# A change to a kernel

A Trainium2 kernel in raw Bass. Each change is traced through the code before it is run; then its result is given, and at the end why.

## The inputs

From the reference program:

~~~python
D_MODEL = 1024
BATCH = 1
SEQ = 512
DEPTH = 2
GRID_W = 64
CTX_LEN = 256
EPS = 1e-6
F32 = jnp.float32
N_EVEN = (DEPTH + 1) // 2
N_ODD = DEPTH // 2
SSD_HEADS = 16
SSD_HEAD_DIM = 64
SSD_INNER = SSD_HEADS * SSD_HEAD_DIM
SSD_GROUPS = 2
SSD_R = SSD_HEADS // SSD_GROUPS
SSD_STATE = 128
SSD_BC = SSD_GROUPS * SSD_STATE
SSD_CHUNK = 128
DT_MIN = 1e-3
DT_MAX = 1e-1
MLSTM_HEADS = 4
MLSTM_QK_DIM = 128
MLSTM_V_DIM = 256
MLSTM_QK = MLSTM_HEADS * MLSTM_QK_DIM
MLSTM_INNER = MLSTM_HEADS * MLSTM_V_DIM
MLSTM_CHUNK = 128
CONV_K = 3
CONV_CH = SSD_INNER + 2 * SSD_BC + 2 * MLSTM_QK
CONV_SPLITS = (SSD_INNER, SSD_BC, SSD_BC, MLSTM_QK, MLSTM_QK)
EVEN_SPLITS = (CONV_CH, SSD_INNER, MLSTM_INNER, MLSTM_INNER, 2 * SSD_HEADS, 2 * MLSTM_HEADS, 2 * MLSTM_HEADS)
EVEN_PROJ = sum(EVEN_SPLITS)
EVEN_MIX = SSD_INNER + MLSTM_INNER
ATT_HEAD_DIM = 64
SWA_HEADS = 8
SWA_KV_HEADS = 2
DENSE_HEADS = 8
DENSE_KV_HEADS = 2
WINDOW = 128
BLOCK = 128
ROPE_THETA = 10000.0
N_GROUPS = 4
~~~

The reference program's inputs, by name, type and shape:

~~~text
x: float32 [1, 512, 1024]
c: float32 [1, 1024]
ctx: float32 [1, 256, 1024]
c_ctx: float32 [1024]
ada_w: float32 [2, 1024, 6144]
ada_b: float32 [2, 6144]
norm1_w: float32 [2, 1024]
norm2_w: float32 [2, 1024]
ev_w_in: float32 [1, 1024, 5680]
ev_conv_w: float32 [1, 3, 2560]
ev_conv_b: float32 [1, 2560]
ev_dt_bias: float32 [1, 2, 16]
ev_a_log: float32 [1, 2, 16]
ev_d_skip: float32 [1, 16]
ev_ssd_norm_w: float32 [1, 1024]
ev_ig_bias: float32 [1, 2, 4]
ev_fg_bias: float32 [1, 2, 4]
ev_mlstm_norm_w: float32 [1, 1024]
ev_w_out: float32 [1, 2048, 1024]
od_w_in: float32 [1, 1024, 1536]
od_sink: float32 [1, 8]
od_q_norm_w: float32 [1, 64]
od_k_norm_w: float32 [1, 64]
od_w_out: float32 [1, 1024, 1024]
moe_w_group: float32 [2, 1024, 4]
moe_w_expert: float32 [2, 1024, 16]
moe_w_gate: float32 [2, 4, 4, 1024, 256]
moe_w_up: float32 [2, 4, 4, 1024, 256]
moe_w_down: float32 [2, 4, 4, 256, 1024]
final_norm_w: float32 [1024]
~~~

## The kernel

This version passes the check below. Parts that the changes do not touch are left out, as marked.

~~~python
from contextlib import ExitStack
import numpy as np
import concourse.bass as bass
from concourse import mybir
from concourse.alu_op_type import AluOpType as ALU
F32 = mybir.dt.float32
BF16 = mybir.dt.bfloat16
I32 = mybir.dt.int32
ACT = mybir.ActivationFunctionType
AX = mybir.AxisListType
P = 128
D = 1024
# ... lines 13 to 16 left out
NT = TOK // P
CT = CTX // P
EPS = 1e-6
BANK = 512
# ... lines 21 to 50 left out
class Kit:
# ... lines 52 to 66 left out
        left = [(n, s) for n, s in zip(self.names, self.sems) if s not in done]
        self.names, self.sems = [n for n, _s in left], [s for _n, s in left]
        self.nc.clear_and_free_semaphores(done)
    def dram(self, name, shape, dt=F32):
        return self.nc.dram_tensor(name, shape, dt).ap()
    def keep(self, name, shape, dt=F32):
        return self.stack.enter_context(self.nc.sbuf_tensor(name, shape, dt))
def phase_front(kit):
    nc, A, consts, aT = kit.nc, kit.A, kit.consts, kit.aT
    with ExitStack() as st:
        sb = lambda n, s, d=F32: st.enter_context(nc.sbuf_tensor(f"fr_{n}", s, d))
        ps = lambda n, s: st.enter_context(nc.psum_tensor(f"fr_{n}", s, F32))
        crow, csil = sb("crow", [16, P]), sb("csil", [16, P])
        prow = sb("prow", [NCOL, P])
        bias, row = sb("bias", [P, BANK]), sb("row", [P, BANK])
        w = [kit.room[:, k * ADA_W:(k + 1) * ADA_W] for k in range(KD - 1)] + [kit.xzo[:, 0:2, :].rearrange("p t d -> p (t d)")]
        x, xn, junk = kit.yacc[:, 0:NT, :], kit.hacc[:, 0:NT, :], sb("junk", [P, D])
        ss, rs = sb("ss", [P, NT]), sb("rs", [P, NT])
        ps_c, ps_m, ps_p = ps("ps_c", [P, BANK]), ps("ps_m", [P, BANK]), ps("ps_p", [P, BANK])
        ps_x = [ps(f"ps_x{j}", [P, KD, P]) for j in range(2)]
        S = lambda n: kit.sem("fr_" + n)
        c_loaded, consts_loaded, bias_cleared, bias_loaded, rows_loaded, ccol_clear = (
            S(n) for n in ("c_loaded", "consts_loaded", "bias_cleared", "bias_loaded", "rows_loaded", "ccol_clear"))
        w_loaded, x_loaded = [S(f"w_loaded{k}") for k in range(KD)], [S(f"x_loaded{T}") for T in range(NT)]
        silu_done, c_turned, ccol_ready, mod_ready, row_ready, p_turned, pcol_ready, m_turned, mcol_ready, scaled = (
            S(n) for n in ("silu_done", "c_turned", "ccol_ready", "mod_ready", "row_ready", "p_turned", "pcol_ready", "m_turned", "mcol_ready", "scaled"))
# ... lines 93 to 99 stand in the diff
                v = A[name]
                src = v.rearrange("a (k p) -> (a k) p", p=P) if cond == 0 else v.rearrange("(k p) -> k p", p=P)
                sp.dma_start(crow[8 * cond:8 * cond + 8, :], src).then_inc(c_loaded, 16)
            sp.dma_start(consts[:, :], A["consts"]).then_inc(consts_loaded, 16)
            for T in range(NT):
                src = A["ctx"][0][T * P:(T + 1) * P, :] if T < CT else A["x"][0][(T - CT) * P:(T - CT + 1) * P, :]
                sp.dma_start(x[:, T, :], src).then_inc(x_loaded[T], 16)
            for k in range(KD):
                sp.dma_start(w[k][:, :], A["ada_w"][0][k * P:(k + 1) * P, 0:ADA_W]).then_inc(w_loaded[k], 16)
            kit.load_first(sp)
        @block.gpsimd
        def _(pool):
            nc.gpsimd.memset(bias[:, :], 0.0).then_inc(bias_cleared, 1)
            nc.gpsimd.memset(kit.ccol[:, :, :], 0.0).then_inc(ccol_clear, 1)
            kit.clear_first(nc)
        @block.scalar
        def _(act):
            act.wait_ge(bias_cleared, 1)
            for j in range(4):
                act.dma_start(bias[32 * j:32 * j + 2, :], A["ada_b"][0, j * BANK:(j + 1) * BANK].partition_broadcast(2)).then_inc(bias_loaded, 16)
            loads = [(prow[COL_W:COL_W + 3 * NCH, :], A["ev_conv_w"][0].rearrange("t (c p) -> (t c) p", p=P)),
                     (prow[COL_B:COL_B + NCH, :], A["ev_conv_b"][0].rearrange("(c p) -> c p", p=P)),
                     (prow[COL_N1:COL_N1 + 16, :], A["norm1_w"].rearrange("l (k p) -> (l k) p", p=P)),
                     (prow[COL_SSD:COL_SSD + 8, :], A["ev_ssd_norm_w"][0].rearrange("(k p) -> k p", p=P)),
                     (prow[COL_ML:COL_ML + 8, :], A["ev_mlstm_norm_w"][0].rearrange("(k p) -> k p", p=P))]
            for dst, src in loads:
# ... lines 126 to 254 left out
def begin_in_even(kit, scope):
    w_in = kit.A["ev_w_in"][0].rearrange("(k p) n -> p k n", p=P)
    kit.w_tail = scope.enter_context(kit.nc.sbuf_tensor("ie_w_tail", [P, KD, TAILW], F32))
    kit.w_conv = [scope.enter_context(kit.nc.sbuf_tensor(f"ie_w_conv{h}", [P, KD, 2 * P], F32)) for h in range(2)]
    kit.tail_clear, kit.tail_loaded = kit.sem("ie_tail_clear"), kit.sem("ie_tail_loaded")
    kit.w_loaded = [kit.sem(f"ie_w_loaded{h}") for h in range(2)]
# ... lines 261 to 268 left out
    kit.clear_first, kit.load_first = clear_first, load_first
def phase_in_even(kit):
# ... lines 271 to 285 left out
    with ExitStack() as st:
        sb = lambda n, s, d=F32: st.enter_context(nc.sbuf_tensor(f"ie_{n}", s, d))
# ... lines 288 to 303 left out
        pu = [st.enter_context(nc.psum_tensor(f"ie_pu{t}", [P, 2 * BANK], F32)) for t in range(2)]
        px = [st.enter_context(nc.psum_tensor(f"ie_px{t}", [P, NT // 3, 4, P], F32)) for t in range(2)]
# ... lines 306 to 330 left out
        kit.z_stored = z_stored = [S(f"z_stored{s}") for s in range(4)]
# ... lines 332 to 351 left out
        def gates(dve, V, ch):
# ... lines 353 to 400 left out
            ch(SCAN(g["mf"][:, :], g["lf"][:, :], g["i"][:, :], 0.0, ALU.add, ALU.max))
            cr = slice(CTX - 1, None, -1)
            lr = slice(TOK - 1, CTX - 1, -1)
            ch(SCAN(g["mb"][:, cr], g["lf"][:, cr], g["i"][:, cr], 0.0, ALU.add, ALU.max))
            ch(SCAN(g["mb"][:, lr], g["lf"][:, lr], g["i"][:, lr], g["mb"][:, 0:1], ALU.add, ALU.max))
            pick(g["mm"][:, :], g["mf"][:, :], g["mb"][:, :], fwd8, bwd8)
            ch(V.memset(gc["min"][:, :], 0.0))
            ch(V.memset(gc["min2"][:, :], 0.0))
            ch(V.tensor_copy(gc["min"][:, 1:NT], g["mf"][:, P - 1:TOK - P:P]))
            ch(V.tensor_copy(gc["min2"][:, 0:1], g["mb"][:, P:P + 1]))
            ch(V.tensor_copy(gc["min2"][:, CT:NT - 1], g["mb"][:, CTX + P:TOK:P]))
            ch(V.tensor_copy(gc["min2"][:, NT - 1:NT], g["mb"][:, 0:1]))
            pick(gc["min"][:, :], gc["min"][:, :], gc["min2"][:, :], fwd8, bwd8)
            ch(TT(g["M"][:, :], g["mm"][:, :], g["b"][:, :], ALU.subtract))
            ch(TT(g["g"][:, :], g["i"][:, :], g["b"][:, :], ALU.subtract))
            pick(gc["end"][:, :], g["M"][:, P - 1:TOK:P], g["M"][:, 0:TOK:P], fwd8, bwd8)
            yield
            ch(TT(chunks(r["f"]), sc["tot"][:, :].unsqueeze(2).to_broadcast([NDT, NT, P]), chunks(r["ac"]), ALU.subtract))
            ch(TT(chunks(g["bf"]), gc["min"][:, :].unsqueeze(2).to_broadcast([NML, NT, P]), chunks(g["M"]), ALU.subtract))
            ch(TT(chunks(g["bb"]), chunks(g["g"]), gc["end"][:, :].unsqueeze(2).to_broadcast([NML, NT, P]), ALU.subtract))
            ch(TT(gc["end2"][:, :], gc["min"][:, :], gc["end"][:, :], ALU.subtract))
            dve.sem_inc(act_needs, 1)
            yield
            V.tensor_copy(packS[0:NDT, :], r["dt"][:, :])
            V.tensor_copy(packS[32:32 + NDT, :], r["ac"][:, :])
            V.tensor_copy(packM[0:NML, :], g["g"][:, :])
            dve.wait_ge(act_gave, 6)
# ... lines 428 to 434 stand in the diff
                     (gc["ib"][:, :], A["ev_ig_bias"].rearrange("a d h -> (a d h)")), (gc["fb"][:, :], A["ev_fg_bias"].rearrange("a d h -> (a d h)"))]
            for dst, src in small:
                sp.dma_start(dst, src.rearrange("(n o) -> n o", o=1)).then_inc(small_loaded, 16)
            for h in range(2):
                sp.dma_start(w_zvo[h][:, :, :], w_in[:, :, CONV_CH + h * BANK:CONV_CH + (h + 1) * BANK]).then_inc(z_loaded[h], 16)
            sp.wait_ge(zeros_ready, 1)
            for p in range(2, PAIRS):
                i, h = p // 2, p % 2
                sp.wait_ge(u_ready, 2 * p - 2)
                sp.dma_start(w_conv[h][:, :, :], w_in[:, :, p * HALF:(p + 1) * HALF]).then_inc(w_loaded[h], 16)
                for q in range(4):
                    sp.dma_start(y_rows[:, LEAST + (i - 1) * SHARE:LEAST + i * SHARE, 4 * h + q, :], zeros[:, :].unsqueeze(1).to_broadcast([P, SHARE, BANK // 4])).then_inc(y_cleared, 16)
            def load_ada(n):
                u, k = ADA_ORDER[n // KD] + 1, n % KD
                cols = u % (ADA_UNITS // DEPTH) * ADA_W
                sp.dma_start(ada_w[n % 3], A["ada_w"][u * DEPTH // ADA_UNITS][k * P:(k + 1) * P, cols:cols + ADA_W]).then_inc(ada_loaded[n % 3], 16)
            def load_z(b):
                sp.wait_ge(z_done, (b - 1) * NT)
                sp.dma_start(w_zvo[b % 2][:, :, :], w_in[:, :, CONV_CH + b * BANK:CONV_CH + (b + 1) * BANK]).then_inc(z_loaded[b % 2], 16)
            for h in range(2):
                sp.wait_ge(u_ready, NCH - 2 + 2 * h)
                load_ada(h)
            sp.wait_ge(feat_ready, NCH)
            load_ada(2)
            bias_view = A["ada_b"].rearrange("l n -> (l n)").rearrange("(u j x) -> j u x", j=4, x=BANK)
            for h in range(2):
# ... lines 461 to 480 left out
            for s in range(4):
                sp.wait_ge(z_stored[s], Z_V * 16)
# ... lines 483 to 576 left out
        def _(pool):
# ... lines 578 to 603 left out
            for m in range(GROUPS):
                b, T, s = m // NT, m % NT, m % 4
                pool.wait_ge(z_taken[s], m // 4 + 2)
                pool.dma_start(kit.zvo[T * P:(T + 1) * P, b * BANK:(b + 1) * BANK], stage[s][:, :]).then_inc(z_stored[s], 16)
                if 2 <= m < GROUPS - 2:
                    pool.wait_ge(z_stored[(m - 2) % 4], (m - 2) // 4 * 16 + 16)
# ... lines 610 to 733 left out
    after = kit.room5[:, 2 * (NT + 1) * D:RING * SLOT]
    kit.room, kit.beside = after[:, 0:20 * TOK], after[:, 20 * TOK:20 * TOK + 2 * BANK]
# ... lines 736 to 742 left out
    kit.rc_tiles = {n: [part(*shape) for _d in range(2)] for n, shape in (
        ("bcq", (12, P)), ("xb", (SSD_HEADS * SSD_P + SSD_GROUPS * SSD_STATE,)), ("kt", (ML_HEADS, ML_QK)), ("v1", (ML_HEADS, ML_V + 1)),
        ("mt", (SSD_HEADS, P)), ("pt", (ML_HEADS, P)), ("qw", (ML_HEADS, P)))}
    kit.rc_loaded = {n: [kit.sem(f"rc_{n}_loaded{d}") for d in range(2)] for n in kit.rc_tiles}
# ... lines 747 to 756 left out
def phase_recurrent(kit):
# ... lines 758 to 762 left out
    STEPS = [(d, i if d == 0 else turn - i) for a, b, turn in ((0, CT, CT - 1), (CT, NT, NT + CT - 1)) for i in range(a, b) for d in range(2)]
    NS = len(STEPS)
    KEEP = NS - 2
    visited = [T in [t for _d, t in STEPS[:n]] for n, (_, T) in enumerate(STEPS)]
    seconds = [n for n in range(NS) if visited[n]]
    LATE = seconds[-2:]
    with ExitStack() as st:
        sb = lambda n, s: st.enter_context(nc.sbuf_tensor(f"rc_{n}", s, F32))
        two = lambda n, s: [sb(f"{n}{d}", s) for d in range(2)]
        ps = lambda n, s: st.enter_context(nc.psum_tensor(f"rc_{n}", s, F32))
        bcq, xb, kt, v1, mt, pt, qw = (kit.rc_tiles[n] for n in ("bcq", "xb", "kt", "v1", "mt", "pt", "qw"))
        neg = sb("neg", [P, NT, NML])
        xdt, xde, kw = two("xdt", [P, SSD_HEADS, SSD_P]), two("xde", [P, SSD_HEADS, SSD_P]), two("kw", [P, ML_HEADS, ML_QK])
        yo, ho = two("yo", [P, HD]), two("ho", [P, MV])
        hst, hcd = two("hst", [P, SSD_HEADS, SSD_P]), two("hcd", [P, SSD_HEADS, SSD_P])
        cst = two("cst", [P, ML_HEADS, NV1])
        cdb, sdb = sb("cdb", [P, NDT, NT]), sb("sdb", [P, NML, NT])
        den, rec = two("den", [P, ML_HEADS]), two("rec", [P, ML_HEADS])
        ps_a, ps_n, ps_s = ps("ps_a", [P, HD]), ps("ps_n", [P, ML_HEADS, BANK]), ps("ps_s", [P, 2 * BANK])
        across = lambda a, n: ps_s[:, a:a + n * P].rearrange("p (g l) -> p g l", l=P)
        qk, cb, cbm = across(0, ML_HEADS), across(BANK, SSD_GROUPS), across(BANK + SSD_GROUPS * P, SSD_GROUPS)
        S = lambda n: kit.sem("rc_" + n)
        SS = lambda n: [S(f"{n}{d}") for d in range(2)]
        bcq_loaded, kt_loaded, pt_loaded, qw_loaded, mt_loaded, xb_loaded, v1_loaded = (
            kit.rc_loaded[n] for n in ("bcq", "kt", "pt", "qw", "mt", "xb", "v1"))
        decays_loaded, ones_ready, neg_ready = S("decays_loaded"), S("ones_ready"), S("neg_ready")
        scores_ready, yoff_ready, num_ready, ydiag_ready, hloc_ready, cloc_ready = (
            S(n) for n in ("scores_ready", "yoff_ready", "num_ready", "ydiag_ready", "hloc_ready", "cloc_ready"))
        relu_done, exp_ready, pexp_ready, ho_ready = (S(n) for n in ("relu_done", "exp_ready", "pexp_ready", "ho_ready"))
        xdt_ready, xde_ready, kw_ready, qw_ready, hcd_ready, y_added, h_added = (
            S(n) for n in ("xdt_ready", "xde_ready", "kw_ready", "qw_ready", "hcd_ready", "y_added", "h_added"))
        y_last, kit.wr_loaded = S("y_last"), S("wr_loaded")
        first_skip, first_gated, first_squared, first_mean, first_root = (
            S(n) for n in ("first_skip", "first_gated", "first_squared", "first_mean", "first_root"))
        kit.first_loaded = first_loaded = S("first_loaded")
        FIRST_Y, FIRST_H = kit.yacc[:, 0, :], kit.hacc[:, 0, :]
# ... lines 799 to 805 stand in the diff
            return ho[n % 2][:, :] if visited[n] else kit.hacc[:, STEPS[n][1], :]
        def added(n, late):
            return len([m for m in seconds if m <= n and (m not in LATE or late)])
        @block.sync
        def _(sp):
            def load(n):
                d, T = STEPS[n]
                rows = slice(T * P, (T + 1) * P)
                def ask(dst, src, loaded):
                    sp.dma_start(dst, src).then_inc(loaded[d], 16)
                sp.wait_ge(scores_ready, n - 1)
                if n >= 4:
                    sp.wait_ge(yoff_ready, n - 3)
                    sp.wait_ge(qw_ready, n - 3)
                ask(bcq[d][:, :, :], feat_v[:, :, rows], bcq_loaded)
                if n >= 4:
                    sp.wait_ge(num_ready, n - 1)
                ask(qw[d][:, :, :], kit.w_rows[4 * d:4 * d + 4, rows].partition_broadcast(P), qw_loaded)
                sp.wait_ge(num_ready, n - 1)
                ask(pt[d][:, :, :], kit.M_rows[4 * d:4 * d + 4, rows].partition_broadcast(P), pt_loaded)
                sp.wait_ge(ydiag_ready, n - 1)
                ask(mt[d][:, :, :], kit.ac_rows[16 * d:16 * d + 16, rows].partition_broadcast(P), mt_loaded)
                sp.wait_ge(hloc_ready, n - 1)
                ask(xb[d][:, :], kit.tokc[rows, 0:HD + 256], xb_loaded)
                if n < KEEP:
                    sp.wait_ge(kw_ready, n - 1)
                    ask(kt[d][:, :, :].rearrange("p h k -> p (h k)"), kit.tokc[rows, 2048:CONV_CH], kt_loaded)
# ... lines 833 to 836 left out
            for n in range(2, NS):
                load(n)
                if n == 4:
                    for s in range(4):
                        sp.wait_ge(kit.z_stored[s], 3 * NT * D // BANK // 4 * 16)
# ... lines 842 to 851 left out
        def _(pool):
# ... lines 853 to 855 left out
            last.then_inc(ones_ready, 1)
            def weigh_q(n):
                d, T = STEPS[n]
                pool.wait_ge(qw_loaded[d], n // 2 * 16)
                pool.wait_ge(bcq_loaded[d], n // 2 * 16 + 16)
                G.tensor_tensor(qw[d][:, :, :], qw[d][:, :, :], bcq[d][:, 4:8, :], ALU.mult).then_inc(qw_ready, 1)
            def weigh_x(n):
                d, T = STEPS[n]
                xs = xb[d][:, 0:HD].rearrange("p (h x) -> p h x", x=SSD_P)
                col = lambda c: kit.tokS[:, T, c + 16 * d:c + 16 * d + 16].unsqueeze(2).to_broadcast([P, SSD_HEADS, SSD_P])
                pool.wait_ge(xb_loaded[d], n // 2 * 16 + 16)
                if n >= 2:
                    pool.wait_ge(ydiag_ready, n - 1)
                G.tensor_tensor(xdt[d][:, :, :], xs, col(0), ALU.mult).then_inc(xdt_ready, 1)
                if n < KEEP:
                    if n >= 2:
                        pool.wait_ge(hloc_ready, n - 1)
                    G.tensor_tensor(xde[d][:, :, :], xs, col(96), ALU.mult).then_inc(xde_ready, 1)
            def weigh_k(n):
                d, T = STEPS[n]
                pool.wait_ge(kt_loaded[d], n // 2 * 16 + 16)
                if n >= 2:
                    pool.wait_ge(cloc_ready, n - 1)
                G.tensor_tensor(kw[d][:, :, :], kt[d][:, :, :], kit.tokM[:, T, 64 + 4 * d:68 + 4 * d].unsqueeze(2).to_broadcast([P, ML_HEADS, ML_QK]),
                                ALU.mult).then_inc(kw_ready, 1)
            def decay(n):
# ... lines 882 to 887 stand in the diff
            def add_up(n):
                d, T = STEPS[n]
                if n not in LATE:
                    pool.wait_ge(yo_ready, n + 1)
                    G.tensor_tensor(kit.yacc[:, T, :], kit.yacc[:, T, :], yo[d][:, :], ALU.add).then_inc(y_added, 1)
                pool.wait_ge(ho_ready, n + 1)
                G.tensor_tensor(kit.hacc[:, T, :], kit.hacc[:, T, :], ho[d][:, :], ALU.add).then_inc(h_added, 1)
            def add_skip():
                heads = kit.xs[:, :].rearrange("p (h x) -> p h x", x=SSD_P)
                pool.wait_ge(first_loaded, 64)
                G.tensor_tensor(heads, heads, kit.dsk[:, :].unsqueeze(2).to_broadcast([P, SSD_HEADS, SSD_P]), ALU.mult).then_inc(first_skip, 1)
                pool.wait_ge(first_skip, 1)
                pool.wait_ge(y_added, added(LAST_TO_0, False))
                G.tensor_tensor(FIRST_Y, FIRST_Y, kit.xs[:, :], ALU.add).then_inc(first_skip, 1)
            weigh_x(0)
            weigh_k(0)
            kit.retire("ie_", kit.z_stored)
            for n in range(NS):
                if 2 <= n < KEEP:
                    decay(n)
                if n + 1 < NS:
                    if n + 1 >= 2:
                        weigh_q(n + 1)
                    weigh_x(n + 1)
                    if n + 1 < KEEP:
                        weigh_k(n + 1)
                if n and visited[n - 1]:
                    add_up(n - 1)
# ... lines 916 to 921 stand in the diff
            ACTV(neg[:, :, :], kit.tokM[:, :, 0:NML], ACT.Copy, scale=-1.0).then_inc(neg_ready, 1)
            def decays_m(n):
                d, T = STEPS[n]
                act.wait_ge(pt_loaded[d], n // 2 * 16 + 16)
                if n == 0:
                    act.wait_ge(neg_ready, 1)
                for h in range(ML_HEADS):
                    last = ACTV(pt[d][:, h, :], pt[d][:, h, :], ACT.Relu, bias=neg[:, T, 4 * d + h:4 * d + h + 1])
                last.then_inc(relu_done, 1)
                act.wait_ge(relu_done, 2 * n + 1)
                ACTV(pt[d][:, :, :], pt[d][:, :, :], ACT.Exp, scale=-1.0).then_inc(pexp_ready, 1)
            def clamp_s(n):
                d, T = STEPS[n]
                act.wait_ge(mt_loaded[d], n // 2 * 16 + 16)
                for h in range(SSD_HEADS):
                    last = ACTV(mt[d][:, h, :], mt[d][:, h, :], ACT.Relu, scale=-1.0, bias=kit.tokS[:, T, 32 + 16 * d + h:33 + 16 * d + h])
                last.then_inc(relu_done, 1)
            def decays_s(n):
                d = n % 2
                act.wait_ge(relu_done, 2 * n + 2)
                ACTV(mt[d][:, :, :], mt[d][:, :, :], ACT.Exp, scale=-1.0).then_inc(exp_ready, 1)
            def give(n):
                d = n % 2
                act.wait_ge(rec_ready, n + 1)
                if visited[n] and n - 2 in seconds:
                    act.wait_ge(h_added, added(n - 2, True))
                for h in range(ML_HEADS):
# ... lines 949 to 959 left out
            for n in range(NS):
                if n + 1 < NS:
# ... lines 962 to 964 left out
                if n + 1 < NS:
                    decays_s(n + 1)
                if n == 7:
                    act.wait_ge(h_added, added(LAST_TO_0, True))
# ... lines 969 to 976 left out
        def _(pe):
# ... lines 978 to 989 left out
            def step(n):
# ... lines 991 to 1025 left out
                if n + 1 < NS:
# ... lines 1027 to 1040 left out
            for n in range(NS):
                step(n)
        @block.vector
        def _(dve):
# ... lines 1045 to 1061 left out
                dve.wait_ge(cbm_ready, 2 * n + 1)
                for g in range(SSD_GROUPS):
                    part = mt[d][:, g * QUARTER:(g + 1) * QUARTER, :]
                    TT(part, part, cbm[:, g:g + 1, :].to_broadcast([P, QUARTER, P]), ALU.mult).then_inc(mt_ready, 1)
            def take_yoff(n):
                d, T = STEPS[n]
                dve.wait_ge(yoff_ready, n - 1)
                if visited[n] and n - 2 in seconds:
                    dve.wait_ge(y_added, added(n - 2, n - 2 in LATE))
                TT(heads(y_place(n)), heads(ps_a[:, :]), kit.tokS[:, T, 64 + 16 * d:80 + 16 * d].unsqueeze(2).to_broadcast([P, SSD_HEADS, SSD_P]),
                   ALU.mult).then_inc(yoff_taken, 1)
            def invert(n):
                d, T = STEPS[n]
                dve.wait_ge(num_ready, n + 1)
                TT(den[d][:, :], ps_n[:, :, ML_V], kit.tokM[:, T, 96 + 4 * d:100 + 4 * d], ALU.max).then_inc(den_ready, 1)
                dve.wait_ge(den_ready, 2 * n + 1)
                STT(den[d][:, :], ps_n[:, :, ML_V], -1.0, den[d][:, :], ALU.mult, ALU.max).then_inc(den_ready, 1)
                dve.wait_ge(den_ready, 2 * n + 2)
                V.reciprocal(rec[d][:, :], den[d][:, :]).then_inc(rec_ready, 1)
            def take_ydiag(n):
                dve.wait_ge(ydiag_ready, n + 1)
                if n < 2:
                    V.tensor_copy(y_place(n), ps_a[:, :]).then_inc(yo_ready, 1)
                else:
                    dve.wait_ge(yoff_taken, n - 1)
                    TT(y_place(n), y_place(n), ps_a[:, :], ALU.add).then_inc(yo_ready, 1)
# ... lines 1088 to 1093 stand in the diff
                    dve.wait_ge(hcd_ready, n - 1)
                    TT(hst[d][:, :, :], hcd[d][:, :, :], heads(ps_a[:, :]), ALU.add).then_inc(h_ready, 1)
            def keep_c(n):
                d, T = STEPS[n]
                dve.wait_ge(cloc_ready, n + 1)
                if n < 2:
                    last = V.tensor_copy(cst[d][:, :, :], ps_n[:, :, 0:NV1])
                else:
                    if n == 2:
                        dve.wait_ge(decays_loaded, 32)
                    for h in range(ML_HEADS):
                        last = STT(cst[d][:, h, :], cst[d][:, h, :], sdb[:, 4 * d + h, T:T + 1], ps_n[:, h, 0:NV1], ALU.mult, ALU.add)
                last.then_inc(c_ready, 1)
            mask_scores(0)
            mask_m(0)
            for n in range(NS):
                d, T = STEPS[n]
                if n >= 2:
                    take_yoff(n)
                mask_s(n)
                invert(n)
                if n == NS - 1:
                    dve.wait_ge(first_root, 1)
                    for row, groups, at in ((FIRST_Y, SSD_GROUPS, 0), (FIRST_H, ML_HEADS, SSD_GROUPS)):
                        w = HD // groups
                        for g in range(groups):
                            V.tensor_scalar(row[:, g * w:(g + 1) * w], row[:, g * w:(g + 1) * w], kit.ors[:, at + g:at + g + 1], None, ALU.mult)
                take_ydiag(n)
                if n + 1 < NS:
# ... lines 1123 to 1142 left out
def phase_out(kit, layer, sources, w_out, K, h_out):
# ... lines 1144 to 1153 left out
    with ExitStack() as st:
        sb = lambda n, s, d=F32: st.enter_context(nc.sbuf_tensor(f"po{layer}_{n}", s, d))
        ps = lambda n, s: st.enter_context(nc.psum_tensor(f"po{layer}_{n}", s, F32))
# ... lines 1157 to 1164 left out
        junk2 = kit.hacc[:, NT, :] if even else junk
        ss, rs = sb("ss", [P, 8]), sb("rs", [P, 8])
        s2, r2 = sb("s2", [P, 2]), sb("r2", [P, count])
        wr, wr_loaded = kit.wr, kit.wr_loaded
        NV = 1 + 2 * len(sources)
        NSRC = len(sources)
        vec = kit.tokS[0:NV * KD, 0, :] if even else sb("vec", [NV * KD, P])
        small = kit.tokM[:, :, :].rearrange("p t c -> p (t c)") if even else sb("small", [P, 5 * P])
        piece = lambda a, *shape: small[:, a:a + int(np.prod(shape))].rearrange("p (a b) -> p a b", b=shape[1])
        vcol, part, shift = piece(0, NV, KD), piece(40, NSRC, 20), piece(80, NSRC, 20)
        prod, wrs = piece(120, KD, 20), [piece(280 + 160 * s, KD, 20) for s in range(NSRC)]
        if even:
            xs, zo, dsk = kit.xs, kit.zo, kit.dsk
        ps_t = ps("ps_t", [P, 2 * KD, P])
        ps_y = ps("ps_y", [P, D])
        ps_r = ps("ps_r", [P, BANK])
        S = lambda n: kit.sem(f"po{layer}_" + n)
        w_loaded, w_act, w_dve = [S(f"w_loaded{q}") for q in range(K // PIECE)], S("w_act"), S("w_dve")
        gate_loaded, mod_loaded, s2_ready = ([S(f"{n}{s}") for s in range(len(sources))] for n in ("gate_loaded", "mod_loaded", "s2_ready"))
        in_loaded, in_free, h_loaded = S("in_loaded"), S("in_free"), [S(f"h_loaded{j}") for j in range(2)]
        skip_ready, yg_ready, squared, ss_ready, rs_half, rs_ready, mix_ready = (
            S(n) for n in ("skip_ready", "yg_ready", "squared", "ss_ready", "rs_half", "rs_ready", "mix_ready"))
        turned, yT_act, yT_dve, y_ready, gated, h_ready, sq_ready, r2_half, r2_ready, tm_ready, t_ready = (
            S(n) for n in ("turned", "yT_act", "yT_dve", "y_ready", "gated", "h_ready", "sq_ready", "r2_half", "r2_ready", "tm_ready", "t_ready"))
        h_stored, t_stored = ([S(f"{n}{j}") for j in range(2)] for n in ("h_stored", "t_stored"))
        kit.t_stored = t_stored
        t_turned, tT_ready, logits_done, logits_out = S("t_turned"), S("tT_ready"), S("logits_done"), S("logits_out")
# ... lines 1192 to 1198 stand in the diff
            else:
                eng.wait_ge(in_loaded, (n - 1) * 48)
        yrow = lambda n: kit.yacc[:, tiles[n][3], :]
        hrow = lambda n: kit.hacc[:, tiles[n][3], :]
        @block.sync
        def _(sp):
            if even:
                w_view = w_out.rearrange("(k p) n -> p k n", p=P)
            def load_in(n):
                T = tiles[n][3]
                rows_T = slice(T * P, (T + 1) * P)
                if even:
                    sp.wait_ge(in_free, n)
                    sp.dma_start(xs[:, :], kit.tokc[rows_T, 0:D]).then_inc(in_loaded, 16)
                    sp.dma_start(zo[:, 0, :], kit.zvo[rows_T, 0:D]).then_inc(in_loaded, 16)
                    sp.dma_start(zo[:, 1, :], kit.zvo[rows_T, 2 * D:3 * D]).then_inc(in_loaded, 16)
            def load_h(n):
                src, t, s, T = tiles[n]
                if n >= 2:
                    sp.wait_ge(h_stored[n % 2], n // 2 * 16)
                    sp.wait_ge(tm_ready, n - 1)
                    sp.wait_ge(t_turned, n - 1)
                sp.dma_start(h[n % 2][:, :], src[t * P:(t + 1) * P, :]).then_inc(h_loaded[n % 2], 16)
            def early_rows(n):
                sp.wait_ge(t_stored[n % 2], n // 2 * 16 + 16)
                load_early(kit, sp, layer, n)
# ... lines 1225 to 1564 left out
        self.before = {q: order[i - RING] if i >= RING else None for i, q in enumerate(order)}
# ... lines 1566 to 1601 left out
def route_stage(kit, layer, tile0, N, st, ps_one, ps_two):
# ... lines 1603 to 1605 left out
    sb = lambda n, s, d=F32: st.enter_context(nc.sbuf_tensor(f"rt{layer}_{n}", s, d))
# ... lines 1607 to 1633 left out
    kit.planned, kit.weighed = planned, weighed
# ... lines 1635 to 1798 left out
    kit.wgu = [kit.slot[s][:, 0:GU].rearrange("p (c k f) -> p c k f", c=2, k=KD) for s in range(RING)]
    kit.wd = [kit.slot[s][:, GU:GU + FF // P * D].rearrange("p (k d) -> p k d", d=D) for s in range(RING)]
    kit.wgu_loaded, kit.wd_loaded = ([kit.sem(f"ex{layer}_{n}{j}") for j in range(RING)] for n in ("wgu_loaded", "wd_loaded"))
    kit.w_views = [A[n][layer].rearrange("g e (p k) f -> (g e) p k f", p=P) for n in ("moe_w_gate", "moe_w_up", "moe_w_down")]
# ... lines 1803 to 1809 left out
    kit.load_c, kit.load_gu, kit.load_d = load_c, load_gu, load_d
# ... lines 1811 to 1816 left out
def begin_experts(kit, layer, scope):
    nc = kit.nc
    kit.xg = [scope.enter_context(nc.sbuf_tensor(f"ex{layer}_xg{j}", [P, D], F32)) for j in range(2)]
    kit.x_loaded = [kit.sem(f"ex{layer}_x_loaded{j}") for j in range(2)]
    def gather_pass(pool, c):
        pool.indirect_dma_start(out=kit.xg[c % 2][:, :], out_offset=None, in_=kit.t,
                                in_offset=bass.IndirectOffsetOnAxis(ap=kit.slots_in[:, c:c + 1], axis=0)).then_inc(kit.x_loaded[c % 2], 16)
    kit.gather_pass = gather_pass
def phase_experts(kit, layer, tile0, N):
    nc, A, consts = kit.nc, kit.A, kit.consts
    places = PLACES[layer]
    NP = places.passes
    WHOLE = places.whole
    WB = NP % 2
    times, slot, nth = places.times, places.slot, places.nth
    held = [len([c for c in range(NP) if c % 2 == s]) for s in range(2)]
    with ExitStack() as st:
        sb = lambda n, s, d=F32: st.enter_context(nc.sbuf_tensor(f"ex{layer}_{n}", s, d))
        ps = lambda n, s: st.enter_context(nc.psum_tensor(f"ex{layer}_{n}", s, F32))
        two = lambda n, s, d=F32: [sb(f"{n}{j}", s, d) for j in range(2)]
        wgu, wd, xg = kit.wgu, kit.wd, kit.xg
        xT, hid, hT, y = two("xT", [P, KD, P]), two("hid", [P, FF]), two("hT", [P, FF // P, P]), two("y", [P, D])
        idx, root = sb("idx", [P, 1], I32), sb("root", [P, 1])
        ps_gu = [ps(f"ps_gu{j}", [P, 2, FF]) for j in range(2)]
        ps_h, ps_x, ps_d = ps("ps_h", [P, 2, FF]), ps("ps_x", [P, KD, P]), ps("ps_d", [P, D])
        S = lambda n: kit.sem(f"ex{layer}_" + n)
        passed, whole_free = S("passed"), S("whole_free")
        route = route_stage(kit, layer, tile0, N, st, ps_d[:, 0:BANK], ps_d[:, BANK:D])
# ... lines 1845 to 1851 stand in the diff
        @block.sync
        def _(sp):
            route["sync"](sp)
            for i, (q, part) in enumerate(places.loads):
                e = sp.value_load(kit.plan[0:1, q:q + 1], min_val=0, max_val=NEXP - 1)
                if part == 0:
                    sp.wait_ge(gu_ready, places.last[places.before[q]] + 1)
                    kit.load_gu(sp, e, slot[q])
                else:
                    sp.wait_ge(d_ready, places.last[places.before[q]] + 1)
                    kit.load_d(sp, e, slot[q])
            sp.wait_ge(d_ready, places.ends[WHOLE] + 1)
            sp.sem_inc(whole_free, 1)
            n = chunks(sp)
            with sp.Fori(0, n) as i:
                e = sp.value_load(kit.plan[0:1, bass.ds(i + NEXP, 1)], min_val=0, max_val=NEXP - 1)
                sp.wait_ge(whole_free, i + 1)
                kit.load_gu(sp, e, WHOLE)
                kit.load_d(sp, e, WHOLE)
            wait_alone(sp, wgu_loaded[WHOLE], n * 32 + times[WHOLE] * 32, passed)
            sp.sem_inc(wgu_loaded[WHOLE], 32)
            if layer == 0:
                for s in kit.odd_slots:
                    sp.wait_ge(d_ready, places.ends[s] + 1)
                kit.load_odd(sp)
            else:
# ... lines 1878 to 1992 left out
        def _(act):
# ... lines 1994 to 2000 left out
            def give(c, s, stored):
                act.wait_ge(d_ready, c + 1)
                if layer == 0:
                    if stored is not None:
                        act.wait_ge(y_stored[s], stored)
# ... lines 2006 to 2029 left out
        def _(dve):
# ... lines 2031 to 2041 left out
            def give(c, s, stored):
                dve.wait_ge(d_ready, c + 1)
                if stored is not None:
                    dve.wait_ge(y_stored[s], stored)
# ... lines 2046 to 2068 left out
def begin_final(kit, scope):
    nc, A = kit.nc, kit.A
    sb = lambda n, s: scope.enter_context(nc.sbuf_tensor(f"fn_{n}", s, F32))
    kit.fx, kit.fgate, kit.fw = sb("x", [P, NT - CT, D]), sb("gate", [P, D]), sb("w", [P, D])
    over = kit.room5[:, 2 * SLOT:4 * SLOT].rearrange("p (a t d) -> p a t d", a=3, d=D)
    kit.fya, kit.fyb, kit.fxn = over[:, 0, :, :], over[:, 1, :, :], over[:, 2, :, :]
    kit.fx_loaded, kit.frow_loaded = kit.sem("fn_x_loaded"), kit.sem("fn_row_loaded")
    kit.fya_loaded, kit.fyb_loaded = ([kit.sem(f"fn_{n}{t}") for t in range(NT - CT)] for n in ("ya_loaded", "yb_loaded"))
# ... lines 2077 to 2085 left out
    kit.load_final_row, kit.load_final, kit.gather_final = load_first, load_rows, gather_rows
def last_stage(kit, st):
# ... lines 2088 to 2090 left out
    sb = lambda n, s: st.enter_context(nc.sbuf_tensor(f"fn_{n}", s, F32))
# ... lines 2092 to 2095 left out
    summed, h_ready, squared, mean_ready, rs_ready, xn_ready, stored, warm = (
        S(n) for n in ("summed", "h_ready", "squared", "mean_ready", "rs_ready", "xn_ready", "stored", "warm"))
# ... lines 2098 to 2133 left out
    def sync(sp):
        for t in range(N):
            sp.wait_ge(xn_ready, t + 1)
            sp.dma_start(kit.out[0][t * P:(t + 1) * P, :], xn[:, t, :]).then_inc(stored, 16)
        sp.wait_ge(stored, 16 * N)
    kit.final = {"scalar": scalar, "vector": vector, "sync": sync}
# ... lines 2140 to 2152 left out
def begin_in_odd(kit, scope):
    nc, A = kit.nc, kit.A
    sb = lambda n, s: scope.enter_context(nc.sbuf_tensor(f"io_{n}", s, F32))
    kit.od_w = kit.room5[:, 2 * SLOT:4 * SLOT].rearrange("p (k n) -> p k n", n=QKV)
    kit.odd_slots = (2, 3)
    kit.wn_row, kit.rope = sb("wn_row", [P, 2, HD]), sb("rope", [P, NT - CT, NROPE])
    kit.cya, kit.cyb = [sb("ya0", [P, D])], [sb("yb0", [P, D])]
    kit.cx, kit.cgate = [sb(f"x{j}", [P, D]) for j in range(3)], [sb(f"gate{s}", [P, D]) for s in range(2)]
    S = lambda n: kit.sem("io_" + n)
    kit.od_loaded, kit.small_loaded, kit.gate_loaded = [S(f"od_loaded{c}") for c in range(3)], S("small_loaded"), S("gate_loaded")
    kit.cx_loaded, kit.cy_loaded = ([S(f"{n}{j}") for j in range(3)] for n in ("cx_loaded", "cy_loaded"))
# ... lines 2164 to 2184 left out
    kit.load_odd_small, kit.load_odd_later, kit.gather_odd = load_small, load_later, gather_rows
    kit.load_odd = load_first
def phase_in_odd(kit):
# ... lines 2188 to 2190 left out
    with ExitStack() as st:
        sb = lambda n, s, d=F32: st.enter_context(nc.sbuf_tensor(f"io_{n}", s, d))
        ps = lambda n, s: st.enter_context(nc.psum_tensor(f"io_{n}", s, F32))
        for n, tiles in (("ya", kit.cya), ("yb", kit.cyb)):
            tiles.extend(sb(f"{n}{j}", [P, D]) for j in range(1, RING))
        ya, yb = kit.cya, kit.cyb
        xn = yb
        wn = sb("wn", [P, NR, HD])
        junk = kit.odd_spare[:, 0:D]
        aT = [sb(f"aT{j}", [P, KD, P]) for j in range(2)]
        css, crs = sb("css", [P, RING, 2]), sb("crs", [P, RING])
        sq, t1, t2 = sb("sq", [P, NR, HD]), sb("t1", [P, 2, NR, HD // 2]), sb("t2", [P, 2, NR, HD // 2])
        t3, t4 = sb("t3", [P, 2, NR, HD // 2]), sb("t4", [P, 2, NR, HD // 2])
        qrot = sb("qrot", [P, 2, 4, P])
        ss, rs = sb("ss", [P, 2, NR]), sb("rs", [P, NR])
        ps_x = ps("ps_x", [P, KD, P])
        ps_w = [ps(f"ps_w{c}", [P, BANK]) for c in range(3)]
        ps_q = ps("ps_q", [P, 2 * 4, P])
        ps_k = ps("ps_k", [P, 2, P])
        S = lambda n: kit.sem("io_" + n)
        y_loaded, x_loaded, w_loaded = kit.cy_loaded, kit.cx_loaded, kit.od_loaded
        wn_ready = S("wn_ready")
        h_stored = [S(f"h_stored{n}") for n in range(NT)]
        first_scaled, summed, h_ready, sq_ready, rc_half, rc_ready, xn_ready, turned, act_out, dve_out = (
            S(n) for n in ("first_scaled", "summed", "h_ready", "sq_ready", "rc_half", "rc_ready", "xn_ready", "turned", "act_out", "dve_out"))
        done = [S(f"done{c}") for c in range(3)]
        taken = [S(f"taken{c}") for c in range(3)]
        r_half, rs_ready, turned_ready, q_turned, k_turned, q_taken, k_taken = (
            S(n) for n in ("r_half", "rs_ready", "turned_ready", "q_turned", "k_turned", "q_taken", "k_taken"))
# ... lines 2220 to 2226 stand in the diff
            kit.load_odd_later(sp)
            for n in range(NT):
                rows_T = slice(n * P, (n + 1) * P)
                if n >= RING:
                    sp.wait_ge(xn_ready, n - RING + 1)
                    if n - RING >= CT:
                        sp.wait_ge(h_stored[n - RING], 16)
                    sp.dma_start(x[n % RING][:, :], kit.h_mid[rows_T, :]).then_inc(x_loaded[n % RING], 16)
        @block.gpsimd
        def _(pool):
            def gather(n):
                j = n % RING
                if n >= RING:
                    pool.wait_ge(turned, n - RING + 1)
                    pool.wait_ge(summed, (n - RING + 1) * 2)
                kit.gather_odd(pool, n)
            for n in range(1, RING):
                gather(n)
            pool.wait_ge(kit.small_loaded, 48)
            for j, heads in enumerate((slice(0, HEADS), slice(HEADS, NR))):
                nc.gpsimd.tensor_copy(wn[:, heads, :], wn_row[:, j, :].unsqueeze(1).to_broadcast([P, heads.stop - heads.start, HD])).then_inc(wn_ready, 1)
            for n in range(NT):
                if n >= CT:
                    pool.wait_ge(h_ready, n + 1)
                    pool.dma_start(kit.h_next[n * P:(n + 1) * P, :], x[n % RING][:, :]).then_inc(h_stored[n], 16)
                if n + RING < NT:
# ... lines 2253 to 2451 left out
def phase_attention(kit):
# ... lines 2453 to 2464 left out
    with ExitStack() as st:
        sb = lambda n, s, d=F32: st.enter_context(nc.sbuf_tensor(f"at_{n}", s, d))
        ps = lambda n, s: st.enter_context(nc.psum_tensor(f"at_{n}", s, F32))
        zero, inner, outer = kit.odd_spare[:, 0:TOK], kit.odd_spare[:, TOK:TOK + 5 * P], kit.odd_spare[:, TOK + 5 * P:TOK + 9 * P]
        sc = [[kit.od_spare[:, (r * 2 + u) * TOK:(r * 2 + u + 1) * TOK] for u in range(2)] for r in range(RING)]
        pT = [[sb(f"pT{b}{u}", [P, NT, 4, P]) for u in range(2)] for b in range(2)]
        sel = sb("sel", [8, 4, 2, HD])
        sink, sink8 = sb("sink", [P, 8]), sb("sink8", [P, 8])
        mx, neg, rsum, snk, es, rec = (kit.cya[0][:, BANK + 16 * n:BANK + 16 * n + 16].rearrange("p (b h) -> p b h", h=8) for n in range(6))
        rec_t, rec_b = kit.cyb[0][0:8, 0:P], kit.cya[0][:, 0:BANK]
        ps_s = [ps(f"ps_s{u}", [P, 2 * BANK]) for u in range(2)]
        ps_t = [ps(f"ps_t{b}", [P, BANK]) for b in range(3)]
        ps_o = ps("ps_o", [P, BANK])
        S = lambda n: kit.sem("at_" + n)
        sink_loaded, masks_ready, sel_ready, s_ready, largest, neg_ready, p_ready, snk_ready, es_ready = (
            S(n) for n in ("sink_loaded", "masks_ready", "sel_ready", "s_ready", "largest", "neg_ready", "p_ready", "snk_ready", "es_ready"))
        t_ready, t_act, t_dve, rec_ready, o_ready, o_taken, chain_v = (
            S(n) for n in ("t_ready", "t_act", "t_dve", "rec_ready", "o_ready", "o_taken", "chain_v"))
        uses, counts = [], {"act": 0, "dve": 0}
        def use(engine, what):
            counts[engine] += 1
            uses.append((engine, counts[engine], what))
        for g in range(NG):
            for u in range(2):
                use("act", ("t", g, u, 0))
                use("dve", ("t", g, u, 1))
            if g >= 4 and g % 4 == 1:
                use("dve", ("rec", g // 4 - 1))
            if g >= 4 and g % 4 == 2:
                use("act", ("spread", g // 4 - 1))
        use("dve", ("rec", NB - 1))
# ... lines 2496 to 2502 stand in the diff
            w_view = A["od_w_out"][0].rearrange("(a u j x) n -> a j u x n", u=2, j=KD // 2, x=HD)
            for k in range(KD):
                for u in range(2):
                    sp.dma_start(kit.ow[k][u * HD:(u + 1) * HD, :], w_view[k // 4, k % 4, u]).then_inc(kit.ow_loaded[k], 16)
            load_router(kit, sp, 1)
        @block.gpsimd
        def _(pool):
            kit.retire("ex0_")
            G = nc.gpsimd
            G.memset(zero[:, :], 0.0)
            G.memset(inner[:, :], 0.0)
            G.memset(outer[:, :], 0.0).then_inc(masks_ready, 1)
            pool.wait_ge(masks_ready, 1)
            G.tensor_copy(inner[:, CTX:CTX + P], consts[:, C_NGE:C_NGE + P])
            G.tensor_copy(inner[:, CTX + 2 * P:CTX + 3 * P], consts[:, C_NLE:C_NLE + P])
            G.tensor_copy(outer[:, CTX + P:CTX + 2 * P], consts[:, C_NLE:C_NLE + P]).then_inc(masks_ready, 1)
            G.tensor_copy(sel[:, :, :, :], consts[0:8, 0:8].rearrange("k (u j) -> k j u", j=4).unsqueeze(3).to_broadcast([8, 4, 2, HD])).then_inc(sel_ready, 1)
        @block.tensor
        def _(pe):
            MM, TR = nc.tensor.matmul, nc.tensor.transpose
            def wait_taken(what):
                engine, k = taken_at[what]
                pe.wait_ge(t_act if engine == "act" else t_dve, k)
            def slot(what):
                r = place[what]
                if r >= 3:
# ... lines 2529 to 2708 left out
def program(nc, A, out):
    with ExitStack() as stack:
        kit = Kit(nc, A, out, stack)
        kit.mod = kit.dram("mod", [2, DEPTH * 6 * D])
        kit.feat, kit.tokc, kit.zvo = kit.dram("feat", [NCH, P, TOK]), kit.dram("tokc", [TOK, CONV_CH]), kit.dram("zvo", [TOK, ZVO])
        kit.ac_rows, kit.M_rows, kit.w_rows = kit.dram("ac_rows", [NDT, TOK]), kit.dram("M_rows", [NML, TOK]), kit.dram("w_rows", [NML, TOK])
        kit.cd_rows, kit.sd_rows = kit.dram("cd_rows", [NDT, NT]), kit.dram("sd_rows", [NML, NT])
        kit.h_mid, kit.h_next, kit.t = (kit.dram(n, [TOK, D]) for n in ("h_mid", "h_next", "t"))
        kit.y = kit.dram("y", [MAXCH * P, D])
        kit.logits, kit.wts = kit.keep("logits", [P, NT, 20]), kit.keep("wts", [P, NT, 2])
        kit.pos, kit.plan = kit.keep("pos", [P, NT, 2], I32), kit.keep("plan", [P, NEXP + MAXGEN + 1], I32)
        kit.slots_in = kit.keep("slots_in", [P, NCK], I32)
        kit.tab, kit.strict_b, kit.ones_b = kit.keep("tab", [P, NROUTE]), kit.keep("strict_b", [P, P], BF16), kit.keep("ones_b", [P, P], BF16)
        kit.wr = kit.keep("wr", [P, KD, 20])
        kit.room5 = kit.keep("room5", [P, RING * SLOT])
        kit.slot = [kit.room5[:, s * SLOT:(s + 1) * SLOT] for s in range(RING)]
        def hold(scope, name, shape):
            return scope.enter_context(nc.sbuf_tensor(name, shape, F32))
# ... lines 2727 to 2787 left out
~~~

## The check

Each version is built for the chip and then run in the instruction-level simulator with its race detector on. The run must end, and the outputs must be finite and agree with the reference within bounds. A version can fail by a data race, a semaphore race, a deadlock, NaN or inf, wrong values, a read of memory that it has not written, or a refusal by the build. The simulator fills memory that was never written with NaN and refuses most reads of bytes that still belong to an earlier tile.

## Change 1, to the kernel above

~~~diff
--- before.py
+++ after.py
@@ -93,7 +93,7 @@
         warm, ss_act, sq_dve, ss_dve, rs_half, rs_ready, xn_act, xn_dve, x_turned, act_out, dve_out = (
             S(n) for n in ("warm", "ss_act", "sq_dve", "ss_dve", "rs_half", "rs_ready", "xn_act", "xn_dve", "x_turned", "act_out", "dve_out"))
         junk2 = sb("junk2", [P, D])
-        block = st.enter_context(nc.Block())
+        block = st.enter_context(nc.Block(no_gpsimd_drain=True))
         @block.sync
         def _(sp):
             for cond, name in enumerate(("c", "c_ctx")):
@@ -428,7 +428,7 @@
             V.tensor_tensor(packS[96:96 + NDT, :], r["f"][:, :], r["dt"][:, :], ALU.mult)
             TS(packM[64:64 + NML, :], g["bb"][:, :], float(ML_QK) ** -0.5, None, ALU.mult).then_inc(packs_ready, 1)
             yield
-        block = st.enter_context(nc.Block())
+        block = st.enter_context(nc.Block(no_gpsimd_drain=True))
         @block.sync
         def _(sp):
             small = [(sc["bias"][:, :], A["ev_dt_bias"].rearrange("a d h -> (a d h)")), (sc["alog"][:, :], A["ev_a_log"].rearrange("a d h -> (a d h)")),
@@ -799,7 +799,7 @@
         LAST_TO_0 = max(n for n in range(NS) if STEPS[n][1] == 0)
         cbm_ready, mt_ready, pt_ready, yoff_taken, yo_ready, den_ready, rec_ready, h_ready, c_ready = (
             S(n) for n in ("cbm_ready", "mt_ready", "pt_ready", "yoff_taken", "yo_ready", "den_ready", "rec_ready", "h_ready", "c_ready"))
-        block = st.enter_context(nc.Block())
+        block = st.enter_context(nc.Block(no_gpsimd_drain=True))
         def y_place(n):
             return yo[n % 2][:, :] if visited[n] else kit.yacc[:, STEPS[n][1], :]
         def h_place(n):
@@ -882,6 +882,8 @@
                 d, T = STEPS[n]
                 if n == 2:
                     pool.wait_ge(decays_loaded, 32)
+                    for stored in kit.z_stored[2:4]:
+                        pool.wait_ge(stored, 3 * NT * D // BANK // 4 * 16)
                 pool.wait_ge(h_ready, n - 1)
                 G.tensor_tensor(hcd[d][:, :, :], hst[d][:, :, :], cdb[:, 16 * d:16 * d + 16, T:T + 1].to_broadcast([P, SSD_HEADS, SSD_P]),
                                 ALU.mult).then_inc(hcd_ready, 1)
@@ -916,6 +918,7 @@
                 if n == 6:
                     add_skip()
             add_up(NS - 1)
+            pool.wait_ge(h_added, NS)
         @block.scalar
         def _(act):
             ACTV = nc.scalar.activation
@@ -1088,6 +1091,9 @@
             def keep_h(n):
                 d = n % 2
                 dve.wait_ge(hloc_ready, n + 1)
+                if n == 1:
+                    for stored in kit.z_stored[2:4]:
+                        dve.wait_ge(stored, 3 * NT * D // BANK // 4 * 16)
                 if n < 2:
                     V.tensor_copy(hst[d][:, :, :], heads(ps_a[:, :])).then_inc(h_ready, 1)
                 else:
@@ -1192,7 +1198,7 @@
         chain_v = S("chain_v")
         cols_loaded, cols_turned, cols_out, part_ready, part_summed, wrs_ready, tab_loaded = (
             S(n) for n in ("cols_loaded", "cols_turned", "cols_out", "part_ready", "part_summed", "wrs_ready", "tab_loaded"))
-        block = st.enter_context(nc.Block())
+        block = st.enter_context(nc.Block(no_gpsimd_drain=True))
         def rows_here(eng, n):
             if n == 1:
                 eng.wait_ge(kit.first_loaded, 112)
@@ -1845,7 +1851,7 @@
         wgu_loaded, wd_loaded, x_loaded, y_stored = kit.wgu_loaded, kit.wd_loaded, kit.x_loaded, [S(f"y_stored{j}") for j in range(2)]
         idx_ready, gu_ready, silu_ready, hid_ready, x_turned, xT_act, xT_dve, h_turned, hT_ready, d_ready, y_act, y_dve = (
             S(n) for n in ("idx_ready", "gu_ready", "silu_ready", "hid_ready", "x_turned", "xT_act", "xT_dve", "h_turned", "hT_ready", "d_ready", "y_act", "y_dve"))
-        block = st.enter_context(nc.Block())
+        block = st.enter_context(nc.Block(no_gpsimd_drain=True))
         def chunks(eng):
             eng.wait_ge(kit.planned, 1)
             return eng.value_load(kit.plan[0:1, NEXP + MAXGEN:NEXP + MAXGEN + 1], min_val=1, max_val=MAXGEN)
@@ -2220,7 +2226,7 @@
         chain_v = S("chain_v")
         KV, QS, QD = range(3)
         ps_kv = lambda T: ps_w[QD if T == CT - 1 else KV]
-        block = st.enter_context(nc.Block())
+        block = st.enter_context(nc.Block(no_gpsimd_drain=True))
         @block.sync
         def _(sp):
             sp.wait_ge(y_loaded[0], 32)
@@ -2496,7 +2502,7 @@
         use("act", ("spread", NB - 1))
         place = {what: r for r, (engine, k, what) in enumerate(uses)}
         taken_at = {what: (engine, k) for engine, k, what in uses}
-        block = st.enter_context(nc.Block())
+        block = st.enter_context(nc.Block(no_gpsimd_drain=True))
         @block.sync
         def _(sp):
             sp.dma_start(sink[:, :], A["od_sink"].rearrange("a h -> (a h)").partition_broadcast(P)).then_inc(sink_loaded, 16)
~~~

### Trace

1. The hunks in order.
 - Front: `Block()` becomes `Block(no_gpsimd_drain=True)`. The printed Pool work there is the memsets of `bias` and `kit.ccol`, plus `clear_first`.
 - Even input: same alteration. Pool work there includes the `pool.dma_start(kit.zvo...)` stores on `z_stored[0..3]` out of `stage[0..3]`.
 - Recurrent: same alteration. Pool work there includes `weigh_*`, `decay`, `add_up`, `add_skip` and `retire`.
 - `decay(n)` at n == 2: Pool gains waits on `kit.z_stored[2]` and `[3]`.
 - End of the recurrent Pool stream: new `pool.wait_ge(h_added, NS)`.
 - `keep_h(n)` at n == 1: the vector queue gains waits on `z_stored[2:4]`.
 - Output phase, experts, odd input, attention: the block flag only.

2. Constants. SEQ 512 plus CTX_LEN 256 gives TOK = 768, so NT = 6 and CT = 2. D = 1024 and BANK = 512. The added threshold `3 * NT * D // BANK // 4 * 16` is 18432 // 512 = 36, // 4 = 9, * 16 = 144. The existing sync wait at `n == 4` uses the same expression.

3. Can 144 be reached on `z_stored[2]` and `[3]`? The store loop is `for m in range(GROUPS)` with `s = m % 4` and one increment of 16 per trip. `b * BANK` walks the 3 * D columns and `T = m % NT` the six tiles, so 36 groups fit the formula. Slot 2 stores at m = 2, 6, ..., 34, nine trips, giving 144. Slot 3 stores at m = 3, ..., 35, also nine. Trip m = 0 stores slot 0 and skips the wait. Trip m = 18 stores slot 2 and waits for group 16 on slot 0 at 4 * 16 + 16 = 80. Trip m = 35 fails `m < GROUPS - 2` and does not wait. Each new threshold is the exact final count, and a DMA's full count means its data has landed, as the Trainium skill's page on DMA says. These waits are reachable.

4. Could `retire("ie_", kit.z_stored)` clear them before they are read? The second argument names the semaphores to be kept out of the clearing, judging by the sync wait on the same `kit.z_stored[s]` at `n == 4` after it. The retire body is in part left out (lines 52 to 66). The Pool `decay(2)` comes after the retire on the same queue. No earlier threshold is reset in the printed lines.

5. Does the vector wait at `keep_h(1)` form a cycle? It needs only the even-input stores, which Pool issued in the earlier block. Pool issues them before reaching the recurrent stream, and their sources depend on `z_taken` from that earlier phase. Nothing in the recurrent phase feeds them. No cycle there.

6. Which memory do those waits cover? `hst` first gets written by `V.tensor_copy(hst[d]...)` at n = 0 and n = 1, and `hcd` by Pool at n = 2. The placement of `stage[2]` and `stage[3]` against these tensors is in left-out lines (288 to 303), so whether slots 0 and 1 also overlap something early cannot be settled here. The last stores of slots 0 and 1, groups 32 and 33, are not waited on by the Pool loop. Its final wait, at m = 33, is for group 31. This remains an open risk of a race, not a finding.

7. Now `pool.wait_ge(h_added, NS)`. How large is NS? `STEPS` runs over i in 0..1 and 2..5 with two directions each, so NS = 12:
 - n0 (0, T0), n1 (1, T1), n2 (0, T1), n3 (1, T0)
 - n4 (0, T2), n5 (1, T5), n6 (0, T3), n7 (1, T4)
 - n8 (0, T4), n9 (1, T3), n10 (0, T5), n11 (1, T2)

8. How often does `h_added` rise? The printed increment is in `add_up`: `G.tensor_tensor(kit.hacc..., ho[d]..., ALU.add).then_inc(h_added, 1)`, once per call. The calls are guarded by `if n and visited[n - 1]: add_up(n - 1)`, then one `add_up(NS - 1)`. By the listing, `visited` is false for n = 0, 1, 4, 5, 6, 7 and true for 2, 3, 8, 9, 10, 11. In the loop, n = 1 makes no call and n = 3 calls `add_up(2)`, giving 1. Then n = 4 calls `add_up(3)`, giving 2. At n = 5 to 8 there is no call. At n = 9, 10 and 11 the calls are `add_up(8)`, `(9)` and `(10)`, giving 5. The trailing `add_up(11)` gives 6.

9. Could another increment supply six more? `h_added` is a semaphore made in this phase. Parts of the scalar stream (949 to 959, 969 to 976) and vector stream (1123 to 1142) are left out, so test against the waits. `act.wait_ge(h_added, added(n - 2, True))` expects exactly `len([m for m in seconds if m <= n])`. The n == 7 wait expects `added(3, True)` = 2. The largest value `added` can produce for h is `added(11, True)` = 6. Extra increments for first visits would let these waits pass before the Pool add they protect. For example n = 10 waits for `added(8, True)` = 3, and counts from tiles copied straight to `hacc` would meet it early. The passing waits therefore agree with one increment per second visit, six in all.

10. Might `NS` mean something else at that line? It is bound once in `phase_recurrent` as `len(STEPS)`, and the same loop uses `for n in range(NS)`. The similar name `NSRC` belongs to `phase_out`. The threshold is 12 against a final count of 6.

11. Follow it on. Pool is the only engine printed as raising `h_added`, and it stands at the wait itself after its last add. It never reaches the block end or the output phase's Pool stream. Other engines finish the recurrent work and then stop at the block's joining point or at the first wait on Pool. Nothing can bring the count from 6 to 12.

12. The remaining flags, briefly. In the front phase `bias` is ordered by `bias_cleared` and `ccol` has `ccol_clear`. In attention the printed Pool results carry `masks_ready` and `sel_ready`. In odd input, `wn_ready` and `h_stored[n]` cover the printed Pool writes. For the output and expert phases most Pool lines are left out. What the removed drain ordered by itself the Trainium skill does not say. A race from the first two blocks would be met earlier, but none is shown by the printed lines.

13. Weighing. The z waits are satisfiable and look well placed. The added end wait asks for 12 where the phase produces 6, on every schedule. The forecast is a hang at the end of the recurrent Pool stream, with a smaller chance that an unordered overlap across an undrained block is reported first.

Verdict before the run: it deadlocks (chance of passing: 4 in 100).

### Result

The version deadlocked.

~~~text
DeadlockException: Deadlock detected!
simulate(): machine quiescent with 5 timeline(s) still parked — deadlock:
  The program has branches, so an instruction said to be still to come may never run.
  Core 0: PL is stuck at I-4093 (UnconditionalBranch, just after kernel.py:896): rc_h_added_131 (Sem137) is 6 and must be >= 12. Everything found on this core that adds to it has run; PL I-2744 (TensorTensor, kernel.py:896) is the last in program order.
  Core 0: SP is stuck at I-4108 (EventSemaphore, just before kernel.py:1233): barrier_Pool_Activation_PE_DVE_SP_release (Sem97) is 0 and must be >= 1. PL I-4110 (EventSemaphore, just before kernel.py:1251) would add 4, but comes 2 instructions after I-4093, where PL is stuck; 6 more instructions would add to it.
  Core 0: PE is stuck at I-4104 (EventSemaphore, just before kernel.py:1462): barrier_Pool_Activation_PE_DVE_SP_release (Sem97) is 0 and must be >= 1. PL I-4110 (EventSemaphore, just before kernel.py:1251) would add 4, but comes 2 instructions after I-4093, where PL is stuck; 6 more instructions would add to it.
  Core 0: DVE is stuck at I-4106 (EventSemaphore): barrier_Pool_Activation_PE_DVE_SP_release (Sem97) is 0 and must be >= 1. PL I-4110 (EventSemaphore, just before kernel.py:1251) would add 4, but comes 2 instructions after I-4093, where PL is stuck; 6 more instructions would add to it.
  ... the rest is left out
~~~

## Trying a fix

Steps 8 and 10 found this fault: `rc_h_added_131` stands at 6 and Pool's added `pool.wait_ge(h_added, NS)` asks for 12. The count must be that of second visits, `added(NS - 1, True)`. The barrier waits of SP, PE and DVE only follow Pool's.

~~~diff
--- before.py
+++ after.py
@@ -919,5 +919,5 @@
                     add_skip()
             add_up(NS - 1)
-            pool.wait_ge(h_added, NS)
+            pool.wait_ge(h_added, added(NS - 1, True))
         @block.scalar
         def _(act):
~~~

`added(NS - 1, True)` is 6, the final count after `add_up(11)`, so Pool passes only once its last add to `hacc` is complete, and the wait still stands in for the removed drain. The deadlock came before the output, expert, odd input and attention phases could finish; a race across one of their undrained blocks may have been hidden. Most of their Pool lines are left out, but the printed ones carry semaphores, so a pass is likelier. Chance of passing: 82 in 100.

The patched version passed the check.

The pass confirms the count: six, the end value of `h_added`, lets Pool go on. The patch cures the hang and keeps the change whole. No run tested any undrained block alone or the recurrent one without this wait, and no chip ran it. The forecast's "the printed ones carry semaphores" is too broad: in attention the memsets of `zero` and `inner` and both copies into `inner` carry no increment of their own.

## Why change 1 failed

The rule is arithmetic from the code: a wait for more than the sum of all the increments the program makes never ends. Before the change this Pool stream ended without such a wait, in a block with the default `Block()`. A chip would hang as well, since the Trainium skill's page on debugging hangs names unsatisfiable semaphore waits among the usual causes; not run.

The trace in hindsight. Steps 7, 8 and 10 decided it. Step 9 reached the absence of further increments by inference past left-out lines, and the message confirms it. Step 9 also misstates one bound: `act.wait_ge(h_added, added(n - 2, True))` counts the second visits with `m <= n - 2`, not `m <= n`; its own example, 3 at n = 10, uses the right bound, so its conclusion stands. Step 11 foresaw the other engines stopping at the joining point, as the printed part of the message reports for SP, PE and DVE.

Step 4 rested on a partly left-out retire body, and step 6 left the placement of `stage` open. Step 12 need not have left open what the removed drain orders: it waits for Pool to go fully idle, as the Trainium skill's page on PSUM says of a drain. The patched version keeps the z waits and all seven `no_gpsimd_drain=True` flags, and the simulator meets those waits and finds no race at the undrained block ends. For the undrained block ends, a clean simulator run does not by itself settle what a chip does.

To carry over. When a wait is added or its threshold changed, count the increments that can reach its semaphore while the waiting stream stands at the wait, guards included, and compare that with the threshold; a loop length is not the count where a condition skips trips.
